# A change to a kernel

A Trainium2 kernel in raw Bass. Each change is traced through the code before it is run; then its result is given, and at the end why.

## The inputs

From the reference program:

~~~python
D_MODEL = 1024
BATCH = 1
SEQ = 512
DEPTH = 2
GRID_W = 64
CTX_LEN = 256
EPS = 1e-6
F32 = jnp.float32
A_HEADS = 4
A_HEAD_DIM = 64
A_WIDTH = A_HEADS * A_HEAD_DIM
A_CHUNK = 128
B_HEADS = 8
B_NOPE = 64
B_ROPE = 32
B_QK = B_NOPE + B_ROPE
B_V = 64
B_WIDTH = B_HEADS * B_V
B_Q_RANK = 256
B_KV_RANK = 128
B_QBLOCK = 128
ROPE_THETA = 10000.0
C_HEADS = 4
C_DK = 64
C_DV = 64
C_KWIDTH = C_HEADS * C_DK
C_WIDTH = C_HEADS * C_DV
C_CHUNK = 64
D_MIX = A_WIDTH + B_WIDTH + C_WIDTH
IN_SPLITS = (A_WIDTH, A_WIDTH, B_Q_RANK, B_KV_RANK, B_ROPE, C_KWIDTH, C_KWIDTH, C_KWIDTH, C_WIDTH, C_WIDTH)
D_IN = sum(IN_SPLITS)
SPLIT_IDX = tuple(sum(IN_SPLITS[:i + 1]) for i in range(len(IN_SPLITS) - 1))
P_HEADS = 8
P_KEY_DIM = 256
P_N_KEYS = 128
P_N_EXPERTS = P_N_KEYS * P_N_KEYS
P_TOPK = 16
P_TOKEN_BLOCK = 128
kernel_name = 'hybrid_dit_gmlp_mla_hgrn2_peer'
_drawn_inputs = setup_inputs
def setup_inputs(seed: int = 0) -> dict:
    key = jax.random.key(seed)
    ks = jax.random.split(key, 26)
    def nrm(k, shape, scale=1.0):
        return jax.random.normal(k, shape, dtype=F32) * scale
    def gain(k, shape):
        return 1.0 + 0.02 * jax.random.normal(k, shape, dtype=F32)
    return {
        'x': nrm(ks[0], (BATCH, SEQ, D_MODEL)),
        'c': nrm(ks[1], (BATCH, D_MODEL)),
        'ctx': nrm(ks[2], (BATCH, CTX_LEN, D_MODEL)),
        'c_ctx': nrm(ks[3], (D_MODEL,)),
        'ln1_w': gain(ks[4], (DEPTH, D_MODEL)),
        'ln2_w': gain(ks[5], (DEPTH, D_MODEL)),
        'w_mod': nrm(ks[6], (DEPTH, D_MODEL, 6 * D_MODEL), 0.5 * D_MODEL ** -0.5),
        'b_mod': nrm(ks[7], (DEPTH, 6 * D_MODEL), 0.02),
        'w_in': nrm(ks[8], (DEPTH, D_MODEL, D_IN), D_MODEL ** -0.5),
        'w_out': nrm(ks[9], (DEPTH, D_MIX, D_MODEL), D_MIX ** -0.5),
        'a_norm_w': gain(ks[10], (DEPTH, A_WIDTH)),
        'a_w_s': nrm(ks[11], (DEPTH, A_HEADS, A_CHUNK, A_CHUNK), A_CHUNK ** -0.5),
        'a_b_s': gain(ks[12], (DEPTH, A_HEADS, A_CHUNK)),
        'b_q_norm_w': gain(ks[13], (DEPTH, B_Q_RANK)),
        'b_w_uq': nrm(ks[14], (DEPTH, B_Q_RANK, B_HEADS * B_QK), B_Q_RANK ** -0.5),
        'b_kv_norm_w': gain(ks[15], (DEPTH, B_KV_RANK)),
        'b_w_ukv': nrm(ks[16], (DEPTH, B_KV_RANK, B_HEADS * (B_NOPE + B_V)), B_KV_RANK ** -0.5),
        'b_q_head_norm_w': gain(ks[17], (DEPTH, B_QK)),
        'b_k_head_norm_w': gain(ks[18], (DEPTH, B_QK)),
        'c_lb_logits': nrm(ks[19], (DEPTH, 2, C_KWIDTH)),
        'c_out_norm_w': gain(ks[20], (DEPTH, C_DV)),
        'p_w_q': nrm(ks[21], (DEPTH, D_MODEL, P_HEADS * P_KEY_DIM), D_MODEL ** -0.5),
        'p_sub_keys': nrm(ks[22], (DEPTH, P_HEADS, 2, P_N_KEYS, P_KEY_DIM // 2), (P_KEY_DIM // 2) ** -0.5),
        'p_u': nrm(ks[23], (DEPTH, P_N_EXPERTS, D_MODEL), D_MODEL ** -0.5),
        'p_v': nrm(ks[24], (DEPTH, P_N_EXPERTS, D_MODEL), 1.0),
    }
def setup_inputs(seed=0):
    import zlib
    import numpy as np
    out = dict(_drawn_inputs(seed))
    spreads = {}
    factors = {'a_norm_w': 2.968,
     'a_b_s': 3.076,
     'b_q_norm_w': 7.634,
     'b_kv_norm_w': 4.848,
     'b_q_head_norm_w': 7.867,
     'b_k_head_norm_w': 6.51,
     'c_out_norm_w': 3.658}
    for name, (base, spread) in spreads.items():
        noise = np.random.default_rng([zlib.crc32(name.encode()), seed]).standard_normal(out[name].shape)
        drawn = base * np.exp(spread * noise) if base else spread * noise
        out[name] = __import__('jax').numpy.asarray(drawn.astype(out[name].dtype))
    for name, factor in factors.items():
        out[name] = (out[name] * factor).astype(out[name].dtype)
    return out
~~~

## The kernel

This version passes the check below. Parts that the changes do not touch are left out, as marked.

~~~python
from collections import defaultdict
from contextlib import ExitStack
import numpy as np
import concourse.bass as bass
from concourse import mybir
P = 128
DEPTH = 2
D = 1024
KD = D // P
NCTX, NLAT = 256, 512
T = NCTX + NLAT
NTT = T // P
# ... lines 13 to 18 left out
ACT = mybir.ActivationFunctionType
AX = mybir.AxisListType
LAT, CTX = (NCTX, NLAT, 0), (0, NCTX, 1)
BH, BN, BR, BV = 8, 64, 32, 64
BQK = BN + BR
PH, NK, TOPK = 8, 128, 16
LEVELS = (64, 32, 16, 8, 4, 2, 1)
NLB = 7
TB = 32
NTB = T // TB
MOD_TILES = 6 * KD
MOD_FIRST = 2 * KD
MOD_LATER = DEPTH * MOD_TILES - MOD_FIRST
MOD_OWN, MOD_NEXT = (32, 16), (24, 8)
OWN0 = (MOD_FIRST, MOD_FIRST + MOD_OWN[0] + MOD_NEXT[0])
NEXT0 = tuple(n + m for n, m in zip(OWN0, MOD_OWN))
assert NEXT0[-1] + MOD_NEXT[-1] == DEPTH * MOD_TILES
# ... lines 36 to 41 left out
N_TILES = DEPTH * LAYER_TILES
# ... lines 43 to 58 left out
GATHERED = (((0, P), (P, P), (NCTX, HALF)), ((NCTX, P), (NCTX + P, HALF)))
PICKS = PH * TOPK
UNITS = tuple(sum(PICKS * n // P for _, n in g) for g in GATHERED)
# ... lines 62 to 74 left out
def segs_of(layer, context_too):
    return (LAT, CTX) if context_too or layer < DEPTH - 1 else (LAT,)
# ... lines 77 to 82 left out
    def upto(self, sem, k=1):
        self.n[sem] += k
        return self.at(sem, self.n[sem])
# ... lines 86 to 95 left out
def build_program(nc, mod_pairs, mod_tiles, tiles, x_in, consts, params, bmod, cond, cond_rows, arow, aws, bw, keys, lblog, rope, expert_pairs, rows0, rows1, gates, out):
    sem_ctx = ExitStack()
    def semaphore(name):
        return sem_ctx.enter_context(nc.semaphore(name))
# ... lines 100 to 122 left out
    psum_V_full = semaphore("psum_V_full")
    psum_V_free = semaphore("psum_V_free")
# ... lines 125 to 130 left out
    dve_chain = semaphore("dve_chain")
# ... lines 132 to 154 left out
    gx_exp = semaphore("gx_exp")
    khT_ready = semaphore("khT_ready")
    states_zero = semaphore("states_zero")
    state_ready = semaphore("state_ready")
    qexp_ready = semaphore("qexp_ready")
# ... lines 160 to 166 stand in the diff
    o_root = semaphore("o_root")
    units_done = semaphore("units_done")
    o_normed = semaphore("o_normed")
    bw_landed = semaphore("bw_landed")
    bsq_ready = semaphore("bsq_ready")
# ... lines 172 to 207 left out
    def place(name, shape, dt=F32, offset=None):
        size = int(np.prod(shape[1:])) * 4
        if offset is None:
            offset = at[0]
            at[0] += (size + 31) // 32 * 32
        return nc.alloc_sbuf_tensor_at(name, shape, dt, offset=offset)
    xT = place("xT", [P, KD, T])
    raw = place("raw", [P, RAW, D])
    SH = at[0]
    split_hi = place("split_hi", [P, SPLIT, KD, P], F32R)
    split_lo = place("split_lo", [P, SPLIT, KD, P], F32R)
    HB = at[0]
    h_hi = place("h_hi", [P, KD, T], F32R)
    h_lo = place("h_lo", [P, KD, T], F32R)
    CW = consts.shape[1]
    cst = place("cst", [P, CW])
    mod = place("mod", [P, DEPTH * MOD_TILES, 2])
    modA = place("modA", [P, DEPTH, 2, KD, 2])
    par = place("par", [P, DEPTH, NPAR])
    bm = place("bm", [P, DEPTH * MOD_TILES])
    lb = place("lb", [P, 8, 4])
    c_raw = place("c_raw", [P, KD, 2])
    small = place("small", [P, 160])
    first_key = place("first_key", [P, 4, 2])
    ident2 = place("ident2", [P, HALF])
    RB = at[0]
    assert RB + 75520 <= nc.sbuf_usable_end, (RB + 75520, nc.sbuf_usable_end)
    def in_r(name, offset, shape, dt=F32):
        assert offset + int(np.prod(shape[1:])) * 4 <= nc.sbuf_usable_end - RB, name
        return place(name, shape, dt, RB + offset)
    o = [0]
    def const(w):
        o[0] += w
        return cst[:, o[0] - w:o[0]]
    ident, ones, bones, iota = const(P), const(P), const(P), const(P)
    iota16 = const(TOPK)
    masks = const(NLB * 64).rearrange("p (l t) -> p l t", l=NLB)
    resets = const(T + 1)
    assert o[0] == CW
    a_wsT = in_r("a_wsT", 71424, [P, 4, P])
    a_bias = in_r("a_bias", 73472, [P, 2, P])
    a_norm = in_r("a_norm", 74496, [P, 256])
    mod_w = [place("mod_w%d" % m, [P, 2, KD, P], F32, SH + 8192 * m) if m < 2 else
             in_r("mod_w%d" % m, 15360 + 8192 * (m - 2), [P, 2, KD, P]) for m in range(MOD_SLOTS)]
    sq = in_r("sq", 0, [P, 2, T])
# ... lines 253 to 257 left out
    krx = in_r("krx", 21504, [P, 2, T])
    ci = in_r("ci", 27648, [P, NTT, 256])
    cq = in_r("cq", 33792, [P, 2, T])
    lf = in_r("lf", 39936, [P, 4, T])
    kk = in_r("kk", 52224, [P, 4, T])
    cb_f = in_r("cb_f", 0, [P, 2, T])
# ... lines 264 to 275 stand in the diff
    lvls = (place("lvl0", [P, 2, NLB, P], F32, SH), place("lvl1", [P, 2, NLB, P], F32, SH + 8192),
            place("lvl2", [P, 2, NLB, P], F32, HL + 12288))
    def halves(ap, offset, m, step):
        return bass.AP(ap.tensor, ap.offset + offset, [list(ap.ap[0]), [2 * m, P // (2 * m)], [step, 2], [1, m]])
    o_sq = in_r("o_sq", 24576, [P, T])
    o_rt = in_r("o_rt", 70656, [P, T])
    w_uq = place("w_uq", [P, 2048 + 1024], F32, SH + 18432)
    bc = in_r("bc", 27648, [P, 4, T])
    pt = in_r("pt", 39936, [P, PT_SLOTS, 2, NLAT])
    vt = place("vt", [P, NTT, BH // 2, 3 * BV], F32, SH)
    qn = in_r("qn", 52224, [P, 2, T])
    kn = in_r("kn", 58368, [P, 2, T])
    q_sq = place("q_sq", [P, T], F32, HL + 18432)
    k_sq = place("k_sq", [P, T], F32, HL + 21504)
    q_raw = place("q_raw", [P, T], F32, HL)
    q_rot = place("q_rot", [P, T], F32, HL + 3072)
    k_raw = place("k_raw", [P, T], F32, HL + 6144)
    h_rt = place("h_rt", [P, 2, T], F32, HL + 9216)
    sums = in_r("sums", 64512, [P, 2, T])
    cond_r = place("cond_r", [P, 2, D], F32, SH + 18432)
    mod_prod = place("mod_prod", [P, D], F32, SH + 18432 + 8192)
    cond_late = in_r("cond_late", 0, [P, 2, D])
    prod_late = in_r("prod_late", 8192, [P, D])
    mod_sum = place("mod_sum", [P, MOD_OWN[0], 2], F32, SH + 18432 + 12288)
# ... lines 300 to 326 left out
    h_wide = place("h_wide", [P, 2 * KD, T], F32, HB)
    y_tok = place("y_tok", [P, KD, T], F32, HL)
# ... lines 329 to 335 left out
    W_hi, W_lo, gel, g_in, rows = [], [], [], [], []
    for l in range(DEPTH):
        n, at_r = DENSE[l][1], 0
        for bufs, name, shape, dt in ((W_hi, "W_hi", [P, 2, n], F32R), (W_lo, "W_lo", [P, 2, n], F32R),
                                      (gel, "gel", [P, 2, n], F32), (g_in, "g_in", [P, 2, n // TB, 4 * TB], F32),
                                      (rows, "rows", [P, RINGS[l], 2 * D], F32)):
            bufs.append(in_r("%s%d" % (name, l), at_r, shape, dt))
            at_r += int(np.prod(shape[1:])) * 4
        assert at_r <= 67328
    psV = nc.alloc_psum_tensor("psV", [P, 4, 512], F32)
    psA = nc.alloc_psum_tensor("psA", [P, 4, 512], F32)
    def resident(q):
        return psV[:, q] if q < 4 else psA[:, q - 3]
    def y_bank(j, c):
        return psV[:, 0] if j == 2 else psA[:, 2 * j + c]
    IN0 = [l * LAYER_TILES for l in range(DEPTH)]
# ... lines 352 to 358 left out
    def recurrence_units(l):
        return [(hp, s, tt, tt == (s + n) // P - 1) for hp in range(2) for s, n, _ in segs_of(l, False)
                for tt in range(s // P, (s + n) // P)]
# ... lines 362 to 364 left out
    def tile_row(n):
        l, t = divmod(n, LAYER_TILES)
        assert t < PLAIN_TILES
        return l * PLAIN_TILES + t
    block = sem_ctx.enter_context(nc.Block())
# ... lines 370 to 375 stand in the diff
        tile_n = [0]
        passed = [0]
        fresh = [None]
        def mm(out_, lhsT, rhs, start, stop, last=False):
            ins = nc.tensor.matmul(out_, lhsT, rhs, start=start, stop=stop)
            if passed[0] and not last:
                ins.then_inc(tile_passed, passed[0])
                passed[0] = 0
            return ins
# ... lines 385 to 390 left out
        def three(out_, a_hi, a_lo, b_hi, b_lo, start, stop):
            mm(out_, a_hi, b_hi, start, False)
            mm(out_, a_hi, b_lo, False, False)
            return mm(out_, a_lo, b_hi, False, stop, last=stop)
        def feature_tile(ring, segs, banks=2):
            w = next_tile()
            ps, full, free = (psA, psum_A_full, psum_A_free) if ring == "A" else (psV, psum_V_full, psum_V_free)
# ... lines 398 to 409 left out
        def token_pair(segs):
            w = next_tile()
            next_tile()
            for s, n, _ in segs:
                f = seen.bank(psum_A_free)
                pe.wait_ge(psum_A_free, seen.upto(psum_A_free, 2))
                for t in range(n // P):
                    tok = slice(s + t * P, s + (t + 1) * P)
# ... lines 418 to 422 left out
        def sum_rows(segs, matrix, src, steps=1, rows=P):
            f = seen.bank(psum_A_free)
            pe.wait_ge(psum_A_free, seen.upto(psum_A_free, 2))
            for b, (s, n, _) in enumerate(segs):
                for k in range(steps):
                    ins = mm(psA[0:rows, f + b, 0:n], matrix, src(k)[:, s:s + n], k == 0, k == steps - 1,
                             last=k == steps - 1)
            ins.then_inc(psum_A_full, 2)
        def modulation():
            f = seen.bank(psum_V_free)
            pe.wait_ge(psum_V_free, seen.upto(psum_V_free, 4))
# ... lines 434 to 439 left out
            ins.then_inc(psum_V_full, 4)
# ... lines 441 to 459 left out
        def in_projection(l):
            own, both = segs_of(l, False), segs_of(l, True)
            for p in range(IN_TILES):
# ... lines 463 to 469 left out
                    feature_tile("V", own)
                    held[l].append(seen.n[psum_V_free])
                elif p not in (5, 9):
                    feature_tile("A", both if p < 4 or p in (10, 13) else own)
                    if p == 11:
                        pe.wait_ge(bsq_ready, seen.upto(bsq_ready))
                        sum_rows(both, ones, lambda k: krx[:, 1])
        def gated_mlp(l):
# ... lines 478 to 480 left out
            for hp in range(2):
                f = seen.bank(psum_V_free)
                pe.wait_ge(psum_V_free, seen.upto(psum_V_free, 2))
                for b, (s, n, _) in enumerate(segs):
                    for t in range(n // P):
                        tt = s // P + t
                        for hd in range(2):
                            h = 2 * hp + hd
                            ins = mm(psV[64 * hd:64 * hd + 64, f + b, t * P:(t + 1) * P], av[:, tt, 64 * h:64 * h + 64],
                                     a_wsT[:, h], True, True, last=hd == 1)
                ins.then_inc(psum_V_full, 2)
        def hgrn(l):
# ... lines 493 to 504 left out
            for i in range(NTT - 1):
                f = seen.bank(psum_V_free)
                pe.wait_ge(psum_V_free, seen.upto(psum_V_free, 2))
                for d in range(2):
                    c = (chunk_f, chunk_b)[d][i]
                    for t in range(2):
                        dt = 2 * d + t
                        ins = mm(psV[:, f, dt * P:(dt + 1) * P], khT[:, c, dt], ci[:, c, t * P:(t + 1) * P],
                                 True, True, last=dt == 3)
                ins.then_inc(psum_V_full, 2)
            pe.wait_ge(qexp_ready, seen.upto(qexp_ready))
            pe.wait_ge(state_ready, seen.upto(state_ready))
            def scores(u):
                hp, _, tt, _ = units[u]
                lvl = lvls[u % 3]
# ... lines 520 to 536 stand in the diff
                t = tt - s // P
                own_tokens = slice(tt * P, (tt + 1) * P)
                o_ = psA[:, fo, t * P:(t + 1) * P]
                ins = mm(o_, states[:, hp, tt], lf[:, hp, own_tokens], True, False, last=True)
# ... lines 541 to 555 stand in the diff
                    out_full[l].append(seen.n[psum_A_free])
                    pe.sem_inc(att_used, 1)
                else:
                    ins.then_inc(att_used, 1)
            units = recurrence_units(l)
            scores(0)
            pe.wait_ge(psum_V_full, seen.n[psum_V_free])
            pe.sem_inc(unit_passed, 1)
            for u, (_, s, tt, _) in enumerate(units):
                if u + 1 < len(units):
                    scores(u + 1)
                if tt == s // P:
                    fo = seen.bank(psum_A_free)
                    out_bank[l].append(fo)
                    pe.wait_ge(psum_A_free, seen.upto(psum_A_free, 2))
                output(u, fo)
        def attention(l):
# ... lines 573 to 576 left out
            def project_q(h):
                f = seen.bank(psum_A_free)
                pe.wait_ge(psum_A_free, seen.upto(psum_A_free, 2))
                for b, (s, n, _) in enumerate(own):
                    for k in range(2):
                        ins = mm(psA[:, f + b, 0:n], uq[:, k, h * P:(h + 1) * P], bq[:, k, s:s + n], k == 0, k == 1, last=k == 1)
                ins.then_inc(psum_A_full, 2)
            def project_k(h):
                f = seen.bank(psum_A_free)
                pe.wait_ge(psum_A_free, seen.upto(psum_A_free, 2))
                for b, (s, n, _) in enumerate(both):
                    ins = mm(psA[0:BN, f + b, 0:n], ukv[:, h * BN:(h + 1) * BN], bkv[:, s:s + n], True, True, last=b == 1)
                ins.then_inc(psum_A_full, 2)
            def square_sums(h):
                pe.wait_ge(headsq, seen.upto(headsq))
                sum_rows(own, ones[0:BQK, 0:BQK], lambda k: q_sq[0:BQK], rows=BQK)
                sum_rows(both, ones[0:BQK, 0:BQK], lambda k: k_sq[0:BQK], rows=BQK)
            def scores(h, s, q):
# ... lines 595 to 597 left out
                for b in range(2):
# ... lines 599 to 602 left out
                    ins = mm(psV[:, 2 + b, 0:e - a], lhsT, kn[0:BQK, h % 2, a:e], True, True, last=True)
# ... lines 604 to 613 left out
            def turned_scores(h, s, n, j):
                f = seen.bank(psum_A_free)
                pe.wait_ge(psum_A_free, seen.upto(psum_A_free, 2))
                for b in range(2):
                    c = (2 * j + b) * P
                    ins = mm(psA[:, f + b, 0:n], kn[0:BQK + 1, h % 2, c:c + P], qn[0:BQK + 1, h % 2, s:s + n], True, True,
                             last=True)
# ... lines 621 to 633 left out
            pe.wait_ge(psum_V_free, seen.n[psum_V_free] + 4)
# ... lines 635 to 644 left out
            for h in range(-1, BH):
# ... lines 646 to 684 left out
                last = (0, NCTX, 0) if context else (s1, n1, 2)
# ... lines 686 to 697 left out
                feature_tile("V", segs)
# ... lines 699 to 702 left out
        def route(l):
            segs = segs_of(l, False)
            pe.wait_ge(keys_landed, seen.upto(keys_landed, 16))
            def score(t):
                pe.wait_ge(q_ready, seen.upto(q_ready))
                f = seen.bank(psum_V_free)
                pe.wait_ge(psum_V_free, seen.upto(psum_V_free, 2))
# ... lines 710 to 713 left out
                ins.then_inc(psum_V_full, 2)
            for t in range(WQ_TILES):
                feature_tile("A", segs)
# ... lines 717 to 729 left out
            pe.wait_ge(psum_V_free, seen.upto(psum_V_free, 2))
# ... lines 731 to 748 left out
            pe.sem_inc(psum_V_full, 2)
            for n in range(EX0[l], EX0[l] + EXPERT_TILES, 2):
                seen.n[raw_landed[n % RAW]] += 16
        def build_gates(l):
            tb0, tb1 = gate_blocks(l)
            assert not passed[0]
            with pe.Fori(0, (tb1 - tb0) // 2) as i:
                seen.enter(i, {oh_ready: 2 * GROUPS, oh_first: 2 * GROUPS, oh_last: GROUPS, psum_A_free: 2 * GROUPS})
                for g in range(2 * GROUPS):
# ... lines 758 to 763 left out
                    for j in range(4):
                        ins = mm(psA[:, f, j * P:(j + 1) * P], onehot[:, g % 4, 1, j], onehot[:, g % 4, 0, j], True, True,
                                 last=True)
# ... lines 767 to 770 left out
        def experts(l):
# ... lines 772 to 782 left out
            def apply_v(w, c, part, first=False, end=False):
                for i in part:
                    k, a, b, q, c0 = pieces[i]
# ... lines 786 to 823 left out
            pe.wait_ge(psum_V_free, seen.n[psum_V_free] + 4)
# ... lines 825 to 838 left out
            for j, (_, count) in enumerate(GATHERED[l]):
                for k in range(KD):
                    y_ = y_token(j)[:, k]
                    c0 = k * count
# ... lines 843 to 852 left out
        pe.sem_inc(psum_V_free, 4)
# ... lines 854 to 865 left out
        pe.wait_ge(psum_V_full, seen.n[psum_V_free])
    @block.sync
    def _(sp):
        seen = Counts()
# ... lines 870 to 939 left out
    def _(pool):
        seen = Counts()
# ... lines 942 to 953 left out
        for l in range(DEPTH):
# ... lines 955 to 968 left out
            def first_one_hots(i, last):
                for g in range(2 * GROUPS):
                    pool.wait_ge(oh_passed, seen.at(oh_passed, base + g - 2 + (2 * GROUPS * steps if last else 0)))
# ... lines 972 to 1003 left out
            last = len(GATHERED[l]) - 1
# ... lines 1005 to 1020 left out
    def _(act):
        seen = Counts()
        seen.n[psum_A_free] = 4
        A = nc.scalar.activation
        splits = [0]
        def split_to(end):
            while splits[0] < end:
# ... lines 1028 to 1033 left out
                A(split_hi[:, n % SPLIT].rearrange("p k n -> p (k n)"), raw[:, n % RAW, :], ACT.Copy).then_inc(hi_done, 1)
# ... lines 1035 to 1065 left out
        def copy_pair(f, segs, fn, dst, rows=slice(0, P), src_rows=None, **kw):
# ... lines 1067 to 1070 left out
        def token_values(dst, segs):
            for s, n, _ in segs:
                f = seen.bank(psum_A_full)
                act.wait_ge(psum_A_full, seen.upto(psum_A_full, 2))
                A(dst[:, s // P:(s + n) // P, :].rearrange("p t c -> p (t c)"), pair(f)[:, 0:2 * n], ACT.Copy).then_inc(psum_A_free, 2)
                act.wait_ge(psum_A_free, seen.upto(psum_A_free, 2))
        def in_projection(l):
# ... lines 1078 to 1127 left out
            for t in range(2):
                banks.append(seen.bank(psum_A_full))
                act.wait_ge(psum_A_full, seen.upto(psum_A_full, 2))
            for t in range(2):
                copy_pair(banks[t], own, ACT.Copy, au[:, t]).then_inc(psum_A_free, 2)
                act.wait_ge(psum_A_free, seen.upto(psum_A_free, 2))
            for t in range(2):
                f, full = held[l][2 * t:2 * t + 2]
                act.wait_ge(psum_V_full, full)
                for b, (s, n, _) in enumerate(own):
                    ins = A(cg[:, t, s:s + n], psV[:, f + b, 0:n], ACT.Silu)
                ins.then_inc(psum_V_free, 2)
                act.wait_ge(psum_V_free, full + 4)
# ... lines 1141 to 1161 left out
        def hgrn(l):
            for tt in range(NTT):
                f = seen.bank(psum_A_full)
                act.wait_ge(psum_A_full, seen.upto(psum_A_full, 2))
                A(khT[:, tt].rearrange("p d n -> p (d n)"), psA[:, f, :], ACT.Copy).then_inc(psum_A_free, 2)
# ... lines 1167 to 1171 left out
            act.wait_ge(gx_exp, seen.upto(gx_exp))
            def decays(u):
                lvl = lvls[u % 3]
                act.wait_ge(lvl_raw, seen.upto(lvl_raw))
                A(lvl[:, 0], lvl[:, 0], ACT.Exp, scale=-1.0)
# ... lines 1177 to 1186 stand in the diff
        def attention(l):
            own, both = segs_of(l, False), segs_of(l, True)
            t0 = own[-1][0]
            act.wait_ge(units_done, seen.upto(units_done))
            A(k_sq[64:96, :], krx[64:96, 0, :], ACT.Square).then_inc(kr_squared, 1)
            act.wait_ge(kr_squared, seen.upto(kr_squared))
            def project_q(h):
# ... lines 1194 to 1197 left out
                for b, (s, n, _) in enumerate(own):
                    A(q_raw[0:BQK, s:s + n], psA[0:BQK, f + b, 0:n], ACT.Copy)
                    A(q_sq[0:BQK, s:s + n], psA[0:BQK, f + b, 0:n], ACT.Square)
                    ins = A(q_rot[64:96, s:s + n], psA[96:128, f + b, 0:n], ACT.Copy)
                ins.then_inc(psum_A_free, 2)
                act.wait_ge(psum_A_free, seen.upto(psum_A_free, 2))
            def project_k(h):
                f = seen.bank(psum_A_full)
                act.wait_ge(psum_A_full, seen.upto(psum_A_full, 2))
                for b, (s, n, _) in enumerate(both):
                    A(k_raw[0:BN, s:s + n], psA[0:BN, f + b, 0:n], ACT.Copy)
# ... lines 1209 to 1212 left out
            def roots(hp=None):
# ... lines 1214 to 1225 left out
                if hp is not None:
                    f = seen.bank(psum_A_full)
                    act.wait_ge(psum_A_full, seen.upto(psum_A_full, 2))
                    if l or hp:
                        act.wait_ge(o_normed, 2 * l + hp)
# ... lines 1231 to 1317 left out
        def mix_high(chunks):
            for k in chunks:
                act.wait_ge(mix_lo, seen.upto(mix_lo))
                A(h_hi[:, k, T0[0]:T], mixF[:, k, T0[0]:T], ACT.Copy).then_inc(mix_ready, 1)
                act.wait_ge(mix_ready, seen.upto(mix_ready))
        def route(l):
            segs = segs_of(l, False)
            for t in range(WQ_TILES):
# ... lines 1326 to 1328 left out
                copy_pair(f, segs, ACT.Copy, q_hp[:, t % 2]).then_inc(psum_A_free, 2)
                act.wait_ge(psum_A_free, seen.upto(psum_A_free, 2))
                act.sem_inc(q_ready, 1)
            for j in range(len(GATHERED[l])):
                f = seen.bank(psum_A_full)
                act.wait_ge(psum_A_full, seen.upto(psum_A_full, 2))
                A(h_token(j), as_h(psA[:, f:f + 2, :].rearrange("p b n -> p (b n)"), j), ACT.Copy).then_inc(psum_A_free, 2)
                act.wait_ge(psum_A_free, seen.upto(psum_A_free, 2))
            act.sem_inc(htok_ready, 1)
            for tt in route_order(l):
# ... lines 1339 to 1345 left out
                A(idxT[:, :, tt * P:(tt + 1) * P],
                                psA[:, f, 0:384].rearrange("p (j t) -> p j t", j=3), ACT.Copy).then_inc(psum_A_free, 1)
# ... lines 1348 to 1352 left out
        def build_gates(l):
# ... lines 1354 to 1362 left out
            def move_gates(i, count):
                for b in range(2):
                    act.wait_ge(g_stored[b], seen.at(g_stored[b], seen.n[g_stored[b]]))
                    seen.n[g_stored[b]] += 16
                    for g in range(b * GROUPS, (b + 1) * GROUPS):
# ... lines 1368 to 1373 left out
                        A(g_buf[:, b, :, 4 * (g - b * GROUPS):4 * (g - b * GROUPS) + 4],
                          psA[:, f, :].rearrange("p (t i) -> p i t", t=4), ACT.Copy).then_inc(psum_A_free, 1)
# ... lines 1376 to 1379 left out
            A(minus_gate[:, start:tb1 * TB], idxT[:, 2, start:tb1 * TB], ACT.Copy, scale=-1.0).then_inc(act_chain, 1)
# ... lines 1381 to 1389 left out
        def experts(l):
# ... lines 1391 to 1396 left out
            def high(c, s):
# ... lines 1398 to 1400 left out
                A(W_hi[l][:, c], gel[l][:, c], ACT.Copy).then_inc(whi_ready, 1)
            unit = [0]
            def weigh(count):
                for _ in range(count):
# ... lines 1405 to 1412 left out
                    A(w, w, ACT.Copy, scale=pick_g[:, u:u + 1]).then_inc(pick_gated, 1)
# ... lines 1414 to 1470 left out
    def _(dve):
        seen = Counts()
        seen.n[psum_V_free] = 4
        V = nc.vector
# ... lines 1475 to 1539 left out
        def value_squares(l):
            t0 = segs_of(l, False)[-1][0] // P
            dve.wait_ge(av_squared, seen.upto(av_squared))
            V.tensor_reduce(small[:, 4 * t0:24], av_sq[:, t0:].rearrange("p t (h c) -> p (t h) c", c=64), AX.X, ALU.add).then_inc(a_sums, 1)
            dve.wait_ge(a_sums, seen.upto(a_sums))
        def value_norm(l):
# ... lines 1546 to 1548 left out
            V.tensor_tensor(v4, v4, small[:, 24 + 4 * t0:48].unsqueeze(2).broadcast_to([P, 24 - 4 * t0, 64]), ALU.mult).then_inc(dve_chain, 1)
            dve.wait_ge(dve_chain, seen.upto(dve_chain))
            dve.wait_ge(aw_landed, seen.upto(aw_landed, 48))
            V.tensor_tensor(av[:, t0:], av[:, t0:], a_norm[:].unsqueeze(1).broadcast_to([P, NTT - t0, 256]), ALU.mult).then_inc(vn_ready, 1)
# ... lines 1553 to 1568 left out
        def in_projection(l):
# ... lines 1570 to 1583 left out
            for sem in (psum_V_full, psum_V_free):
                seen.n[sem] += 4
        def gated_mlp(l):
            segs = segs_of(l, False)
            for hp in range(2):
                f = seen.bank(psum_V_full)
                dve.wait_ge(psum_V_full, seen.upto(psum_V_full, 2))
# ... lines 1591 to 1594 left out
                ins.then_inc(psum_V_free, 2)
                dve.wait_ge(psum_V_free, seen.upto(psum_V_free, 2))
            t0 = segs[-1][0]
            V.tensor_tensor(mixF[:, 0:2, t0:T], mixF[:, 0:2, t0:T], au[:, :, t0:T], ALU.mult)
        def hgrn(l):
            own = segs_of(l, False)
            units = recurrence_units(l)
            def log_decays(u):
                hp, _, tt, _ = units[u]
                lvl = lvls[u % 3]
# ... lines 1605 to 1621 left out
            V.tensor_tensor(kk_sum[:], kk[:, 0:2], kk[:, 2:4], ALU.add).then_inc(dve_chain, 1)
# ... lines 1623 to 1632 left out
            for d in range(2):
                ins = V.tensor_tensor(lf[:, 2 * d:2 * d + 2, t0:T], lf[:, 2 * d:2 * d + 2, t0:T], cq[:, :, t0:T], ALU.mult)
# ... lines 1635 to 1637 left out
            for i in range(NTT - 1):
                f = seen.bank(psum_V_full)
                dve.wait_ge(psum_V_full, seen.upto(psum_V_full, 2))
                for d in range(2):
                    order = chunk_f if d == 0 else chunk_b
                    c, nxt = order[i], order[i + 1]
                    for t in range(2):
                        dt = 2 * d + t
                        for r in (slice(0, 64), slice(64, 128)):
                            ins = V.scalar_tensor_tensor(
                                states[r, dt, nxt, r], states[r, dt, c, r], small[r, 52 + 6 * dt + c:53 + 6 * dt + c],
                                psV[r, f, dt * P + r.start:dt * P + r.stop], ALU.mult, ALU.add)
                ins.then_inc(psum_V_free, 2)
                dve.wait_ge(psum_V_free, seen.upto(psum_V_free, 2))
            dve.sem_inc(state_ready, 1)
            def decayed(u):
                hp, _, tt, _ = units[u]
                lvl = lvls[u % 3]
                c0 = tt * P
                dve.wait_ge(lvl_exp, seen.upto(lvl_exp))
                for li, m in enumerate(LEVELS):
                    k3 = halves(lvl[:, 0, li], 0, m, m)
                    V.tensor_tensor(k3, k3, halves(kk[:, hp, c0:c0 + P], 0, m, 2 * T + m), ALU.mult)
                V.tensor_tensor(lvl[:, 1], lvl[:, 1], cq[:, hp, c0:c0 + P].unsqueeze(1).broadcast_to([P, NLB, P]),
                                ALU.mult).then_inc(qk_ready, 1)
                dve.wait_ge(qk_ready, seen.upto(qk_ready))
# ... lines 1664 to 1678 stand in the diff
                if not end:
                    return
                f = out_bank[l][groups[0]]
                groups[0] += 1
                n = (tt + 1) * P - s
                dve.wait_ge(psum_A_full, out_full[l][groups[0] - 1])
                o_ = mixF[:, 6 + hp, s:s + n]
                V.tensor_copy(o_, psA[:, f, 0:n]).then_inc(dve_chain, 1)
                dve.wait_ge(dve_chain, seen.upto(dve_chain))
                V.tensor_tensor(o_, o_, psA[:, f + 1, 0:n], ALU.add).then_inc(psum_A_free, 2)
# ... lines 1689 to 1699 left out
            dve.wait_ge(att_used, seen.upto(att_used, 2))
# ... lines 1701 to 1703 left out
        def attention(l):
            own, both = segs_of(l, False), segs_of(l, True)
            t0 = own[-1][0]
            def pcol(name, rows=slice(0, P), i=0):
                return par[rows, l, PAR[name] + i:PAR[name] + i + 1]
            R = slice(64, 96)
# ... lines 1710 to 1721 left out
            V.tensor_tensor(krx[R, 0], krx[R, 0], krx[R, 1], ALU.add).then_inc(dve_chain, 1)
            dve.wait_ge(dve_chain, seen.upto(dve_chain))
            N = slice(0, 64)
            def project(h, part):
# ... lines 1726 to 1732 left out
                else:
# ... lines 1734 to 1736 left out
                    V.tensor_tensor(q_raw[R, t0:T], q_raw[R, t0:T], q_rot[R, t0:T], ALU.add).then_inc(dve_chain, 1)
# ... lines 1738 to 1741 left out
            def row_max(b, q):
# ... lines 1743 to 1748 left out
                V.tensor_reduce(dst, src, AX.X, ALU.max, negate=True).then_inc(negmax_ready, 1)
                dve.wait_ge(negmax_ready, seen.upto(negmax_ready))
            def divide(hp):
                dve.wait_ge(acc_free, 1 + l * BH + 2 * hp + 2)
# ... lines 1753 to 1759 left out
            def modulate(h, call):
# ... lines 1761 to 1770 left out
                V.tensor_tensor_reduce(w, w, cond_late[:, 1], 1.0, 0.0, ALU.mult, ALU.add, mod_sum[:, i, 1:2]).then_inc(mod_passed, 1)
# ... lines 1772 to 1804 left out
            V.tensor_tensor(mod[:, n, :], mod_sum[:, 0:MOD_OWN[l]], bm[:, n].unsqueeze(2).broadcast_to([P, MOD_OWN[l], 2]),
                            ALU.add).then_inc(dve_chain, 1)
# ... lines 1807 to 1820 left out
        def add_gated(l, part, k, f, segs, banks=2):
# ... lines 1822 to 1824 left out
            ins.then_inc(psum_V_free, banks)
            dve.wait_ge(psum_V_free, seen.upto(psum_V_free, banks))
        def x_signal():
            dve.sem_inc(x_ready, 1)
        def route(l):
            segs = segs_of(l, False)
            tts = [(b, tt, tt - s // P) for b, (s, n, _) in enumerate(segs) for tt in range(s // P, (s + n) // P)]
            for t in range(WQ_TILES):
                split_to(min(WQ0[l] + t + 3, EX0[l]))
                f = seen.bank(psum_V_full)
                dve.wait_ge(psum_V_full, seen.upto(psum_V_full, 2))
# ... lines 1836 to 1844 left out
                ins.then_inc(psum_V_free, 2)
                dve.wait_ge(psum_V_free, seen.upto(psum_V_free, 2))
# ... lines 1847 to 1857 left out
            for tt in route_order(l):
# ... lines 1859 to 1902 left out
                V.tensor_tensor(best[:], best[:], small[:, 128:136].unsqueeze(2).broadcast_to([P, PH, TOPK]), ALU.subtract).then_inc(cand_raw, 1)
                dve.wait_ge(cand_raw, seen.upto(cand_raw))
                for two in range(2):
                    V.tensor_tensor(eq[:], ab_f[:, two].unsqueeze(2).broadcast_to([P, P, TOPK]),
                                             iota16.unsqueeze(1).broadcast_to([P, P, TOPK]), ALU.is_equal).then_inc(dve_chain, 1)
                    dve.wait_ge(dve_chain, seen.upto(dve_chain))
                    e4 = eq[:].rearrange("p (h k) a -> p h k a", h=PH)
                    V.tensor_tensor(e4, e4, sit[:, :, two, :].unsqueeze(2).broadcast_to([P, PH, TOPK, TOPK]), ALU.mult).then_inc(dve_chain, 1)
                    dve.wait_ge(dve_chain, seen.upto(dve_chain))
                    V.tensor_tensor(eq_sum[:, :, 0:8], eq[:, :, 0:8], eq[:, :, 8:16], ALU.add).then_inc(dve_chain, 1)
                    dve.wait_ge(dve_chain, seen.upto(dve_chain))
                    V.tensor_tensor(eq_sum[:, :, 8:12], eq_sum[:, :, 0:4], eq_sum[:, :, 4:8], ALU.add).then_inc(dve_chain, 1)
                    dve.wait_ge(dve_chain, seen.upto(dve_chain))
                    V.tensor_tensor(eq_sum[:, :, 12:14], eq_sum[:, :, 8:10], eq_sum[:, :, 10:12], ALU.add).then_inc(dve_chain, 1)
                    dve.wait_ge(dve_chain, seen.upto(dve_chain))
                    V.tensor_tensor(sel[:, two], eq_sum[:, :, 12], eq_sum[:, :, 13], ALU.add).then_inc(dve_chain, 1)
                    dve.wait_ge(dve_chain, seen.upto(dve_chain))
                dve.wait_ge(cand_exp, seen.upto(cand_exp))
                V.tensor_reduce(small[:, 136:144], best[:], AX.X, ALU.add).then_inc(dve_chain, 1)
# ... lines 1922 to 1925 left out
                if tt in starts:
                    j = starts.index(tt)
                    count = GATHERED[l][j][1]
                    half = slice(0, count)
                    h1 = PH * count // P
                    for part, (i_, g_) in enumerate(((pick_i[half, j * PICKS:j * PICKS + count], pick_g[half, j * PICKS:j * PICKS + count]),
                                                     (spare_i[half], spare_g[half]))[0:P // count]):
                        c0 = slice(part * count, (part + 1) * count)
                        hs = slice(part * h1, (part + 1) * h1)
# ... lines 1935 to 1941 left out
                V.tensor_tensor(sel[:, 2].rearrange("p (h k) -> p h k", h=PH), best[:],
                                small[:, 136:144].unsqueeze(2).broadcast_to([P, PH, TOPK]), ALU.mult).then_inc(sel_ready, 1)
                dve.wait_ge(sel_ready, seen.upto(sel_ready))
            f = seen.bank(psum_V_full)
            dve.wait_ge(psum_V_full, seen.upto(psum_V_full, 2))
            n = slice(NEXT0[l], NEXT0[l] + MOD_NEXT[l])
            V.tensor_tensor(mod[:, n, :], psV[:, f, 0:2 * MOD_NEXT[l]].rearrange("p (n j) -> p n j", j=2),
                            bm[:, n].unsqueeze(2).broadcast_to([P, MOD_NEXT[l], 2]), ALU.add).then_inc(psum_V_free, 2)
            dve.wait_ge(psum_V_free, seen.upto(psum_V_free, 2))
# ... lines 1951 to 1970 left out
        def experts(l):
# ... lines 1972 to 1987 left out
            def dot(u):
# ... lines 1989 to 1992 left out
                V.tensor_tensor_reduce(row, row, h_token(j), 1.0, 0.0, ALU.mult, ALU.add, pick_w[:, u:u + 1]).then_inc(dot_done, 1)
# ... lines 1994 to 2051 left out
            for j, (t0, count) in enumerate(GATHERED[l]):
                dve.wait_ge(y_full, seen.upto(y_full))
                which = 0 if t0 >= NCTX else 1
                for k in range(KD):
                    c0 = k * count
# ... lines 2057 to 2084 left out
        V.tensor_tensor(mod[:, n:MOD_FIRST, :], mod_sum[:, 0:MOD_FIRST - n],
                        bm[:, n:MOD_FIRST].unsqueeze(2).broadcast_to([P, MOD_FIRST - n, 2]), ALU.add).then_inc(dve_chain, 1)
        dve.wait_ge(dve_chain, seen.upto(dve_chain))
        f = seen.bank(psum_V_full)
        dve.wait_ge(psum_V_full, seen.upto(psum_V_full, 4))
        V.tensor_tensor(mod[:, 0:n, :], psV[:, f, 0:2 * n].rearrange("p (n j) -> p n j", j=2),
                        bm[:, 0:n].unsqueeze(2).broadcast_to([P, n, 2]), ALU.add).then_inc(psum_V_free, 4)
        dve.wait_ge(psum_V_free, seen.upto(psum_V_free, 4))
        def norm_scales(l, w):
            name = ("ln1", "ln2")[w]
            scale = mod[:, l * MOD_TILES + w * 24 + 8:l * MOD_TILES + w * 24 + 16, :]
            V.scalar_tensor_tensor(modA[:, l, w], scale, 1.0,
                                   par[:, l, PAR[name]:PAR[name] + 8].unsqueeze(2).broadcast_to([P, KD, 2]),
                                   ALU.add, ALU.mult).then_inc(dve_chain, 1)
            dve.wait_ge(dve_chain, seen.upto(dve_chain))
        dve.wait_ge(lb_exp, seen.upto(lb_exp))
        V.tensor_tensor(lb[:, 2, :], lb[:, 3, :], lb[:, 4, :], ALU.add).then_inc(dve_chain, 1)
# ... lines 2102 to 2108 left out
        for l in range(DEPTH):
# ... lines 2110 to 2115 left out
            for t in range(OUT_TILES):
                split_to(OUT0[l] + t + 3)
                f = seen.bank(psum_V_full)
                dve.wait_ge(psum_V_full, seen.upto(psum_V_full, 2))
# ... lines 2120 to 2128 left out
def shape_constants():
    p = np.arange(P)
    ident = np.eye(P)
    ones = np.ones((P, P))
    bones = (p[:, None] // 64 == p[None, :] // 64).astype(float)
    iota = np.broadcast_to(p[None, :], (P, P))
    iota16 = np.broadcast_to(np.arange(TOPK)[None, :], (P, TOPK))
    s, t = np.arange(64)[:, None], np.arange(64)[None, :]
    masks = np.zeros((P, NLB, 64))
    for li, m in enumerate(LEVELS[1:]):
        same = s // (2 * m) == t // (2 * m)
        masks[:, li] = np.tile(same & (s // m % 2 != t // m % 2), (2, 1))
    masks[:, NLB - 1] = np.tile(s == t, (2, 1))
    resets = np.broadcast_to((np.arange(T + 1) % P != 0)[None, :], (P, T + 1))
    f32 = np.float32
    n = np.arange(NLAT)
    inv = (f32(10000.0) ** (-np.arange(BR // 4, dtype=f32) / f32(BR // 4))).astype(f32)
# ... lines 2146 to 2149 left out
    rope = np.zeros((BR, 2, 2, T))
# ... lines 2151 to 2153 left out
    parts = [ident, ones, bones, iota, iota16, masks.reshape(P, -1), resets]
    return np.ascontiguousarray(np.concatenate(parts, axis=1).astype(f32)), rope.reshape(BR, 4, T).astype(f32)
# ... lines 2156 to 2160 left out
def kernel(x, c, ctx, c_ctx, ln1_w, ln2_w, w_mod, b_mod, w_in, w_out, a_norm_w, a_w_s, a_b_s,
# ... lines 2162 to 2165 left out
    A = np.asarray
# ... lines 2167 to 2176 left out
    tiles = np.empty((DEPTH * PLAIN_TILES, P, D), np.float32)
    expert_pairs = np.empty((DEPTH * EXPERT_TILES // 2, P, 2, D), np.float32)
# ... lines 2179 to 2183 left out
    for l in range(DEPTH):
# ... lines 2185 to 2242 left out
~~~

## The check

Each version is built for the chip and then run in the instruction-level simulator with its race detector on. The run must end, and the outputs must be finite and agree with the reference within bounds. A version can fail by a data race, a semaphore race, a deadlock, NaN or inf, wrong values, a read of memory that it has not written, or a refusal by the build. The simulator fills memory that was never written with NaN and refuses most reads of bytes that still belong to an earlier tile.

## Change 1, to the kernel above

~~~diff
--- before.py
+++ after.py
@@ -160,7 +160,7 @@
     lvl_raw = semaphore("lvl_raw")
     lvl_exp = semaphore("lvl_exp")
     qk_ready = semaphore("qk_ready")
-    att_ready = semaphore("att_ready")
+    far_ready = semaphore("far_ready")
     att_used = semaphore("att_used")
     unit_passed = semaphore("unit_passed")
     osq_ready = semaphore("osq_ready")
@@ -264,12 +264,12 @@
     cb_b = in_r("cb_b", 64512, [P, 2, T])
     cb = [cb_f[:, 0], cb_f[:, 1], cb_b[:, 0], cb_b[:, 1]]
     av_sq = in_r("av_sq", 12288, [P, NTT, 256])
-    attm = in_r("attm", 70656, [P, 2, NLB, 64])
+    attm = in_r("attm", 70656, [P, 2, 2, NLB, 64])
     kk_sum = in_r("kk_sum", 6144, [P, 2, T])
     mixF = place("mixF", [P, KD, T], F32, HB)
     HL = HB + KD * T * 4
     au = place("au", [P, 2, T], F32, HB + 6144)
-    att = place("att", [P, 2, 2, 2, 64], F32, HB + 6144)
+    far_att = place("far_att", [P, 2, 2, 64], F32, HB + 6144)
     cg = place("cg", [P, 2, T], F32, HB + 12288)
     states = place("states", [P, 4, NTT, P], F32, HL)
     khT = place("khT", [P, NTT, 4, P], F32, HL + 12288)
@@ -370,6 +370,8 @@
     held = [[] for _ in range(DEPTH)]
     out_full = [[] for _ in range(DEPTH)]
     out_bank = [[] for _ in range(DEPTH)]
+    score_full = [[] for _ in range(DEPTH)]
+    score_bank = [[] for _ in range(DEPTH)]
     @block.tensor
     def _(pe):
         seen = Counts()
@@ -520,17 +522,20 @@
                 pe.wait_ge(qk_ready, seen.upto(qk_ready))
                 f = seen.bank(psum_V_free)
                 pe.wait_ge(psum_V_free, seen.upto(psum_V_free, 2))
-                for hd in range(2):
-                    r = slice(64 * hd, 64 * hd + 64)
-                    for half in range(2):
-                        hs = slice(64 * half, 64 * half + 64)
-                        other = slice(64 - 64 * half, 128 - 64 * half)
-                        cs = slice(tt * P + 64 * half, tt * P + 64 * half + 64)
-                        for li in range(1, NLB):
-                            mm(psV[hs, f + hd, (li - 1) * 64:li * 64], lvl[r, 0, li, hs], lvl[r, 1, li, hs], True, True)
-                        mm(psV[hs, f + hd, 384:448], kk_sum[r, hp, cs], cq[r, hp, cs], True, True)
-                        ins = mm(psV[hs, f + hd, 448:512], lvl[r, 0, 0, hs], lvl[r, 1, 0, other], True, True,
-                                 last=hd == 1 and half == 1)
+                score_bank[l].append(f)
+                score_full[l].append(seen.n[psum_V_free])
+                corners = [(hd, half) for half in range(2) for hd in range(2)]
+                rows = [slice(64 * hd, 64 * hd + 64) for hd in range(2)]
+                for li in range(1, NLB):
+                    for hd, half in corners:
+                        mm(psV[rows[half], f + hd, (li - 1) * 64:li * 64], lvl[rows[hd], 0, li, rows[half]],
+                           lvl[rows[hd], 1, li, rows[half]], True, True)
+                for hd, half in corners:
+                    cs = slice(tt * P + 64 * half, tt * P + 64 * half + 64)
+                    mm(psV[rows[half], f + hd, 384:448], kk_sum[rows[hd], hp, cs], cq[rows[hd], hp, cs], True, True)
+                for hd, half in corners:
+                    ins = mm(psV[rows[half], f + hd, 448:512], lvl[rows[hd], 0, 0, rows[half]],
+                             lvl[rows[hd], 1, 0, rows[1 - half]], True, True, last=hd == 1 and half == 1)
                 ins.then_inc(psum_V_full, 2)
             def output(u, fo):
                 hp, s, tt, end = units[u]
@@ -541,15 +546,22 @@
                 if u + 1 < len(units):
                     ins.then_inc(unit_passed, 1)
                 mm(o_, states[:, 2 + hp, tt], lf[:, 2 + hp, own_tokens], False, False)
-                pe.wait_ge(att_ready, seen.upto(att_ready))
-                for hd in range(2):
+                pe.wait_ge(psum_V_free, score_full[l][u] + 4)
+                corners = [(hd, half) for half in range(2) for hd in range(2)]
+                for li in range(NLB):
+                    for hd, half in corners:
+                        h = 2 * hp + hd
+                        hs = slice(64 * half, 64 * half + 64)
+                        c0 = t * P + 64 * half
+                        mm(psA[64 * hd:64 * hd + 64, fo + half, c0:c0 + 64], ci[hs, tt, h * 64:(h + 1) * 64],
+                           attm[hs, u % 2, hd, li], half == 1 and li == 0, half == 1 and li == NLB - 1, last=True)
+                pe.wait_ge(far_ready, seen.upto(far_ready))
+                for hd, half in corners:
                     h = 2 * hp + hd
-                    for half in range(2):
-                        hs = slice(64 * half, 64 * half + 64)
-                        for far in range(2):
-                            c0 = t * P + 64 * (half ^ far)
-                            ins = mm(psA[64 * hd:64 * hd + 64, fo + half, c0:c0 + 64], ci[hs, tt, h * 64:(h + 1) * 64],
-                                     att[hs, u % 2, far, hd], half == 1, half == 1 or far == 1, last=True)
+                    hs = slice(64 * half, 64 * half + 64)
+                    c0 = t * P + 64 * (1 - half)
+                    ins = mm(psA[64 * hd:64 * hd + 64, fo + half, c0:c0 + 64], ci[hs, tt, h * 64:(h + 1) * 64],
+                             far_att[hs, u % 2, hd], half == 1, True, last=True)
                 if end:
                     ins.then_inc(psum_A_full, 2)
                     pe.wait_ge(psum_A_full, seen.n[psum_A_free])
@@ -1177,10 +1189,18 @@
                 A(lvl[:, 1], lvl[:, 1], ACT.Exp).then_inc(lvl_exp, 1)
                 act.wait_ge(lvl_exp, seen.upto(lvl_exp))
             units = recurrence_units(l)
+            units_before = sum(len(recurrence_units(j)) for j in range(l))
+            def far_scores(u):
+                f = score_bank[l][u]
+                act.wait_ge(psum_V_full, score_full[l][u])
+                if u >= 2:
+                    act.wait_ge(att_used, units_before + u - 1)
+                A(far_att[:, u % 2], psV[:, f:f + 2, 448:512], ACT.Copy).then_inc(far_ready, 1)
             decays(0)
             for u, (hp, s, tt, end) in enumerate(units):
                 if u + 1 < len(units):
                     decays(u + 1)
+                far_scores(u)
                 if end:
                     seen.n[psum_A_full] += 2
                     seen.n[psum_A_free] += 2
@@ -1664,15 +1684,11 @@
             def scores(u):
                 f = seen.bank(psum_V_full)
                 dve.wait_ge(psum_V_full, seen.upto(psum_V_full, 2))
-                V.tensor_tensor(attm[:], psV[:, f:f + 2, 0:448].rearrange("p h (l t) -> p h l t", l=NLB),
-                                masks.unsqueeze(1).broadcast_to([P, 2, NLB, 64]), ALU.mult).then_inc(dve_chain, 1)
-                dve.wait_ge(dve_chain, seen.upto(dve_chain))
                 if u >= 2:
                     dve.wait_ge(att_used, seen.upto(att_used))
-                V.tensor_copy(att[:, u % 2, 1], psV[:, f:f + 2, 448:512]).then_inc(psum_V_free, 2)
-                V.tensor_reduce(att[:, u % 2, 0], attm[:].rearrange("p h l t -> p h t l"), AX.X, ALU.add).then_inc(att_ready, 1)
+                V.tensor_tensor(attm[:, u % 2], psV[:, f:f + 2, 0:448].rearrange("p h (l t) -> p h l t", l=NLB),
+                                masks.unsqueeze(1).broadcast_to([P, 2, NLB, 64]), ALU.mult).then_inc(psum_V_free, 2)
                 dve.wait_ge(psum_V_free, seen.upto(psum_V_free, 2))
-                dve.wait_ge(att_ready, seen.upto(att_ready))
             groups = [0]
             def collect(u):
                 hp, s, tt, end = units[u]
~~~

### Trace

1. The diff, in order.
 - Semaphore `att_ready` becomes `far_ready`.
 - `attm` at 70656 grows to `[P, 2, 2, NLB, 64]`.
 - `att` at `HB + 6144` becomes `far_att [P, 2, 2, 64]`.
 - Lists `score_full` and `score_bank` are added.
 - PE `scores` records bank and count, and reorders its matmuls in psV pair `f, f+1`.
 - PE `output` waits on `psum_V_free`, runs seven near levels from `attm`, then waits on `far_ready` and runs the far part from `far_att` into `fo, fo+1`.
 - ACT gains `far_scores`, reading psV columns 448:512.
 - DVE `scores` keeps only the masked multiply of columns 0:448. The copy, the reduce and the `att_ready` wait go.

2. Space. `attm` takes 2·2·7·64·4 = 7168 bytes, so it ends at 77824, where it used to end at 74240. The printed assert guarantees only 75520, so 2304 bytes more are needed. RAW, SPLIT and NPAR are in omitted lines, so the total cannot be formed. `far_att` takes 1024 bytes where `att` took 2048.

3. New overlap of `attm`. Slot 1 covers 74240..77824, hence part of `a_bias` (73472..74496) and all of `a_norm` (74496..75520). `a_norm` is read by DVE in `value_norm`, and `a_bias` belongs to the gated MLP. Both come before any unit's `scores` on the DVE queue, and the MLP ends each pass with `dve.wait_ge(psum_V_free, ...)`. `a_wsT` is read by PE in `gated_mlp`, before any unit's scores, and its `psum_V_full` was awaited. The layer 1 reload by DMA is omitted. The three loads share `aw_landed` (48), and two of them already overlapped the old `attm`. Nothing printed goes wrong here.

4. Count convention. PE's first wait is for 2, while the semaphore is primed with 4. If unit u records N, then `psum_V_full` reaches N when its matmuls finish, and `psum_V_free` reaches N + 4 when DVE releases it. `held` uses the same pair, `full` and `full + 4`. So `pe.wait_ge(psum_V_free, score_full[l][u] + 4)` means the `attm` multiply of u is complete. For u = 0 with N = n that is n + 4, and scores(1) has recorded n + 2. For the last unit no later scores exist, but DVE still adds its 2. The wait is met.

5. Can DVE overwrite an `attm` slot while PE reads it? For u = 2, slot 0, DVE first does `seen.upto(att_used)`, a count of 1, which comes with the last far matmul of output(0), after all near ones. MATMULs complete in order. At a segment end, PE waits `psum_A_full` before `pe.sem_inc(att_used, 1)`. In layer 0 there are 12 units: 10 waits in the loop and 2 at `upto(att_used, 2)`. Layer 1 has 8 units: 6 and 2. The counts agree.

6. `far_att` slots on ACT: `units_before + u - 1` is 1 at u = 2 of layer 0, 10 at u = 11, and 13 at u = 2 of layer 1 (`units_before` 12). Each is the count after unit u-2. `far_ready` rises once per unit and PE waits once per unit. The bytes alias `au[:, 0, 0:256]`, last read by DVE at the end of `gated_mlp`. ACT's first write follows `psum_V_full` of unit 0, which needs `qk_ready` from a later instruction on DVE's FIFO queue. That reader is ahead.

7. Can PE reuse the psV pair before ACT has read it, since `psum_V_free` now comes from DVE alone? scores(2) uses the pair of unit 0. On PE the sequence is scores(0), scores(1), output(0), scores(2), and output(0) contains the `far_ready` wait for unit 0. The attention matmuls after the last unit are likewise behind its `far_ready`. Hence no overwrite.

8. Accumulation. Bank `fo` starts with the states matmul; near and far of half 0 follow with start False. In bank `fo + 1`, near level 0 starts at columns +64, levels 1..6 add, and only then does the far matmul start at columns +0. Its `first_mm` clears bits, not data, and no near addition follows. The two hd values write quadrants 0-1 and 2-3, so one hd's start leaves the other alone. Row tile `half` always goes to bank `fo + half`; in `scores`, row tile `hd` goes to `f + hd`. No bank × quadrant gets two 64-row tiles among the reordered neighbours.

9. Values. Summing masked levels and then multiplying by `ci` equals adding the seven products. `attm[hs, u % 2, hd, li]` is 64 × 64, matching the old reduced tile. Far data for key half goes to `64 * (1 - half)`, as `half ^ 1` did.

10. Deadlock. ACT runs decays(u+1), far_scores(u), decays(u+2). far_scores(u) needs PE scores(u), which needs DVE decayed(u), and output(u-2), which needs DVE scores(u-2). The DVE loop's order is omitted; one unit of lookahead, which the ACT and PE loops share, gives no cycle.

11. Do ACT and DVE now meet in one PSUM bank? ACT: `act.wait_ge(psum_V_full, score_full[l][u])`, then reads `psV[:, f:f+2, 448:512]`. DVE: `dve.wait_ge(psum_V_full, ...)` with the same N, then reads `psV[:, f:f+2, 0:448]`. A bank is 512 fp32, so both reads lie in banks f and f+1 on all four quadrants. For u = 0 neither has another wait. For u ≥ 2 both wait for the same `att_used` count. ACT never waits for `psum_V_free` here, and DVE never waits for `far_ready`. Before the change DVE made both reads itself. The Trainium skill's PSUM page says two engines on one bank × quadrant collide, reads against reads and disjoint columns included, and that guarding must go by bank. DVE's read covers 896 elements per partition, so a simultaneous release overlaps unless ACT is late with decays(u+1). Nothing orders the pair in any of the 20 units.

12. Weighing. The riskiest sharing by address, psV reuse and the `attm` slots, is closed by `far_ready`, `att_used` and `psum_V_free`. Two doubts remain: the unseen 2304 bytes, and the unordered ACT and DVE reads of one bank pair. The second rests on printed lines and on a stated hardware rule; its uncertainty is whether the detector counts two reads. The forecast is a PSUM bank conflict between `far_scores` and the DVE multiply.

Verdict before the run: it fails with a data race (chance of passing: 40 in 100).

### Result

The version failed with a data race.

~~~text
PsumBankConflict: PSUM bank conflict (core 0): DVE READ(psV) and the earlier Activation READ(psV) both use PSUM bank 2, partitions 0-31, and nothing orders them: the earlier instruction is Activation instruction #116 and engine DVE is only synchronized with Activation instructions through #115.
Prior Instruction I-12240 : ACT Activation wait:S[psum_V_full]>=24 out=[dt.float32@far_att_94_set:[[256, 128], [1, 128]]] in=[dt.float32@psV_set+1472:[[2048, 128], [512, 2], [1, 64]], 0, 1, 0] func=ActivationFunctionType.Copy  update:S[far_ready]++1
Current Instruction I-20652 : DVE TensorTensor out=[dt.float32@attm_90_set:[[1792, 128], [1, 896]]] in=[dt.float32@psV_set+1024:[[2048, 128], [512, 2], [1, 448]], dt.float32@cst_55_set+528:[[1745, 128], [0, 2], [1, 448]]] op=AluOpType.mult  update:S[psum_V_free]+=2
~~~

## Trying a fix

Step 11 found this. The ACT wait `psum_V_full>=24` is `score_full` of unit 0; its 64-column read at `psV_set+1472` and the DVE's 448-column read at `psV_set+1024` share bank 2. The repair orders ACT after the multiply's release, 24 + 4 = 28, for every unit.

~~~diff
--- before.py
+++ after.py
@@ -1193,5 +1193,5 @@
             def far_scores(u):
                 f = score_bank[l][u]
-                act.wait_ge(psum_V_full, score_full[l][u])
+                act.wait_ge(psum_V_free, score_full[l][u] + 4)
                 if u >= 2:
                     act.wait_ge(att_used, units_before + u - 1)
~~~

The multiply's completion now precedes the far copy, and `far_ready` in `output` still holds PE off the pair. A cycle would need `decayed(u + 2)` before DVE `scores(u)`; the message, with DVE synchronized only through #115, excludes that for unit 0, and later units likely follow the same loop. The remaining risks are a late-unit semaphore ordering on `far_ready` and left-out users of the enlarged `attm` bytes; they weigh less than the closed conflict. Chance of passing: 83 in 100.

The patched version passed the check.

The run confirms the order and shows no cycle or second fault; the patched version was not run on a chip. The patch cures the fault. It gives up letting `far_scores` read a pair before or during DVE's multiply of that unit, while keeping the far copy on ACT. That later units follow the same DVE order was a guess at left-out lines, marked likely. The printed lines show no other place with this slip.

## Why change 1 failed

The deciding rule is that accesses by two engines to one PSUM bank and 32-partition quadrant must be ordered, two reads included, whichever columns they take. It comes from the message and from the Trainium skill's PSUM page.

Before the change DVE made both reads, so one engine's queue held them.

A chip would be harmed too whenever the reads overlap: the page reports the collision error and mostly wrong read data. This kernel was not run on a chip.

The trace in hindsight. Step 11 decided it, with the right cause. Step 4 is false in "PE's first wait is for 2": the printed `modulation` waits for 4, and DVE's printed prologue takes `psum_V_full` by 4 and frees 4 before the layers. The relation N to N + 4 still holds, and the patched version rests on it. The first result settles step 12's doubt whether two reads count: they do. It also settles step 2's space doubt, since the failing version was built with `attm` ending at 77824. Steps 3 and 10 rested partly on left-out lines; the patched version's pass bears out that no cycle arises. Step 11's "in any of the 20 units" (12 + 8) also leans on the left-out DVE loop; the message shows one pair.

To carry over. When a change gives a PSUM access, read or write, to another engine, check that something orders the two engines per bank and quadrant, even for two reads of disjoint columns released by the same semaphore count.
